# A change to a kernel

A Trainium2 kernel in Tile. Each change is traced through the code before it is run; then its result is given, and at the end why.

## The inputs

From the reference program:

~~~python
D_MODEL = 2048
BATCH = 1
SEQ = 256
DEPTH = 1
PLE_DIM = 256
M_HEADS = 4
M_QK_DIM = 128
M_V_DIM = 256
M_CONV = 4
M_CHUNK = 64
F_BIAS_LO = 3.0
F_BIAS_HI = 6.0
A_HEADS = 8
A_HEAD_DIM = 128
MOBA_BLOCK = 256
MOBA_TOPK = 3
A_QCHUNK = 16
ROPE_THETA = 500000.0
ROPE_DIM = A_HEAD_DIM // 4
D_FF = 4 * D_MODEL
EPS = 1e-6
M_QK_W = M_HEADS * M_QK_DIM
M_V_W = M_HEADS * M_V_DIM
A_W = A_HEADS * A_HEAD_DIM
SPLITS = (M_QK_W, M_QK_W, M_V_W, M_V_W, M_HEADS, M_HEADS, A_W, A_W, A_W, D_MODEL, D_MODEL)
IN_WIDTH = M_QK_W * 2 + M_V_W * 2 + M_HEADS * 2 + A_W * 3 + D_MODEL * 2
kernel_name = 'hybrid_mlstm_moba_block'
_first_inputs = setup_inputs
~~~

The reference program's inputs, by name, type and shape:

~~~text
x: float32 [1, 256, 2048]
p: float32 [1, 1, 256, 256]
positions: int32 [1, 256]
attn_norm: float32 [1, 2048]
w_in: float32 [1, 2048, 10248]
b_if: float32 [1, 2, 4]
conv_w: float32 [1, 4, 1024]
conv_b: float32 [1, 1024]
m_out_norm: float32 [1, 1024]
w_up_m: float32 [1, 1024, 2048]
w_up_a: float32 [1, 1024, 2048]
w_out: float32 [1, 2048, 2048]
mlp_norm: float32 [1, 2048]
w_ff1: float32 [1, 2048, 8192]
w_ff2: float32 [1, 8192, 2048]
ple_norm: float32 [1, 2048]
w_ple_gate: float32 [1, 2048, 2048]
w_ple_proj: float32 [1, 256, 2048]
final_norm: float32 [2048]
~~~

## The kernel

This version passes the check below.

~~~python
from contextlib import ExitStack
import numpy as np
import concourse.bass as bass
import concourse.tile as tile
from concourse import mybir
F32 = mybir.dt.float32
F32R = mybir.dt.float32r
I32 = mybir.dt.int32
AF = mybir.ActivationFunctionType
OP = mybir.AluOpType
AX = mybir.AxisListType
D = 2048
T = 256
FF = 8192
EPS = 1e-6
NEG = -3.0e38
MH, MQK, MV = 4, 128, 256
AH, DH = 8, 128
SCALE = 128 ** -0.5
OFF = dict(mq=0, mk=512, mv=1024, mo=2048, mi=3072, mf=3076, aq=3080, ak=4104, av=5128,
           gm=6152, ga=8200)
LOOK = 3
STAGE = 4
BEYOND = 0.4
HOP = 0.14
WARM = 10
ZBUFS = 6
C_G1, C_G2, C_G3, C_G4, C_CW, C_CB, C_MN, C_BIF = 0, 16, 32, 48, 64, 96, 104, 112
NCOL = 113
K_ID, K_CA, K_CB, K_FR, K_SG, NCON = 0, 128, 384, 768, 769, 770
def plan():
    g = []
    for n in range(2):
        g.append(("av", n))
    g += [("mq", 0), ("mk", 0), ("gate", 0), ("mv", 0), ("mv", 1), ("mo", 0), ("mo", 1)]
    for n in range(2):
        g += [("aq", n), ("ak", n)]
    for n in range(4):
        g += [("gm", n), ("um", n)]
    for n in range(4):
        g += [("ga", n), ("ua", n)]
    for n in range(4):
        g.append(("wo", n))
    for j in range(4):
        g += [("f1", 4 * j + n) for n in range(4)] + [("f2", 4 * j + n) for n in range(4)]
    for n in range(4):
        g += [("pp", n), ("pg", n)]
    return g
def pack_weights(w_in, w_up_m, w_up_a, w_out, w_ff1, w_ff2, w_pg, w_pp):
    def rows(w):
        return w.reshape(-1, 2, 128, 512).transpose(0, 2, 1, 3).reshape(-1, 128, 1024)
    def tiles(w):
        t = w.reshape(w.shape[0] // 128, 128, -1, 128).transpose(2, 0, 1, 3)
        return t.reshape(-1, 8, 128, 128).transpose(0, 2, 1, 3).reshape(-1, 128, 1024)
    out = []
    for name, n in plan():
        c = slice(512 * n, 512 * n + 512)
        if name == "gate":
            w = np.zeros((D, 128), np.float32)
            w[:, 0:4] = w_in[:, OFF["mi"]:OFF["mi"] + 4]
            w[:, 32:36] = w_in[:, OFF["mf"]:OFF["mf"] + 4]
        elif name in OFF:
            o = OFF[name] + 512 * n
            w = w_in[:, o:o + 512]
        elif name == "um":
            w = w_up_m[:, c]
        elif name == "ua":
            w = w_up_a[:, c]
        elif name == "wo":
            w = w_out[:, c]
        elif name == "f1":
            w = w_ff1[:, c]
        elif name == "f2":
            j, m = divmod(n, 4)
            w = w_ff2[2048 * j:2048 * j + 2048, 512 * m:512 * m + 512]
        elif name == "pg":
            w = w_pg[:, c]
        else:
            w = w_pp[:, c]
        out.append(rows(w) if name in ("av", "mv") else tiles(w))
    return np.concatenate(out)
class Block:
    def __init__(self, ctx, tc, aps):
        self.tc, self.nc, self.d = tc, tc.nc, aps
        E = ctx.enter_context
        self.cp = E(tc.tile_pool(name="const", bufs=1))
        self.sp = E(tc.tile_pool(name="stage", bufs=STAGE))
        self.wp = E(tc.tile_pool(name="w", bufs=LOOK + 1))
        self.bp = E(tc.tile_pool(name="blk", bufs=36))
        self.gp = E(tc.tile_pool(name="g4", bufs=11))
        self.tp = E(tc.tile_pool(name="tmp", bufs=2))
        self.ps = E(tc.tile_pool(name="ps", bufs=8, space=bass.MemoryType.PSUM))
        self.t = {"act": 0.0, "dve": 0.0, "pe": 0.0}
        self.when = {}
        self.last = 0.0
        self.forcing = False
        self.now = 0
        self.tasks = []
        self.done = set()
        self.open = 0
        self.inside = {}
        self.forced = []
        self.rest = None
    @staticmethod
    def span(ap):
        lo = ap.offset % ap.ap[0][0]
        return lo, lo + sum(st * (n - 1) for st, n in ap.ap[1:]) + 1
    def ready(self, *aps):
        r = 0.0
        for ap in aps:
            if hasattr(ap, "ap"):
                lo, hi = self.span(ap)
                for a, b, t in self.when.get(ap.name, ()):
                    if a < hi and lo < b:
                        r = max(r, t)
        return r
    def take(self, eng, cost, out, *ins):
        end = max(self.t[eng], self.ready(*ins)) + cost
        self.t[eng] = end
        lo, hi = self.span(out)
        old = self.when.get(out.name, ())
        self.when[out.name] = [w for w in old if not (lo <= w[0] and w[1] <= hi)]
        self.when[out.name].append((lo, hi, end + HOP))
        self.last = max(self.last, end + HOP)
    @staticmethod
    def n(ap):
        r = 1
        for s in ap.shape[1:]:
            r *= s
        return r
    def act(self, out, in_, func, **kw):
        aps = [v for v in kw.values() if hasattr(v, "ap")]
        self.take("act", (self.n(out) + 112 * (1 + len(aps))) / 1200, out, in_, *aps)
        self.nc.scalar.activation(out, in_, func, **kw)
    def copy(self, out, in_):
        self.take("act", (self.n(out) + 112) / 1200, out, in_)
        self.nc.scalar.copy(out, in_)
    def tcopy(self, out, in_):
        self.take("dve", (self.n(out) + 66) / 960, out, in_)
        self.nc.vector.tensor_copy(out, in_)
    def tt(self, out, a, b, op):
        self.take("dve", (self.n(out) + 66) / 960, out, a, b)
        self.nc.vector.tensor_tensor(out, a, b, op=op)
    def ts(self, out, a, s1, s2, op0, op1=None):
        self.take("dve", (self.n(out) + 66) / 960, out, a, s1, s2)
        if op1 is None:
            self.nc.vector.tensor_scalar(out, a, s1, None, op0)
        else:
            self.nc.vector.tensor_scalar(out, a, s1, s2, op0, op1)
    def stt(self, out, a, s, b, op0, op1):
        self.take("dve", (self.n(out) + 120) / 960, out, a, s, b)
        self.nc.vector.scalar_tensor_tensor(out, a, s, b, op0, op1)
    def scan(self, out, a, b, op0, op1):
        self.take("dve", (self.n(out) + 66) / 960, out, a, b)
        self.nc.vector.tensor_tensor_scan(out, a, b, 0.0, op0, op1)
    def rowmax(self, out, in_):
        self.take("dve", (self.n(in_) + 66) / 960, out, in_)
        self.nc.vector.reduce_max(out, in_, axis=AX.X)
    def shuffle(self, out, in_, mask):
        self.take("dve", (self.n(out) + 66) / 960, out, in_)
        self.nc.vector.stream_shuffle(out, in_, mask)
    def recip(self, out, in_):
        self.take("dve", (8 * self.n(out) + 66) / 960, out, in_)
        self.nc.vector.reciprocal(out, in_)
    def mm(self, out, lhsT, rhs, start=True, stop=True):
        passes = 1 if rhs.dtype == F32R else 4
        self.take("pe", passes * max(0.026, self.n(rhs) / 2400 + 0.0025), out, lhsT, rhs)
        self.nc.tensor.matmul(out, lhsT=lhsT, rhs=rhs, start=start, stop=stop)
    def flip(self, out, in_, ident):
        self.take("pe", 0.218, out, in_)
        self.nc.tensor.transpose(out, in_, ident)
    def spawn(self, gen, front=False):
        t = [gen, 0, 0.0]
        if front:
            self.tasks.insert(0, t)
        else:
            self.tasks.append(t)
    def advance(self, t):
        self.last = 0.0
        try:
            w = next(t[0])
            t[1] = self.now + (w or 0)
            if self.last:
                t[2] = self.last
        except StopIteration:
            self.tasks.remove(t)
    def side(self):
        lim = self.t["pe"] + BEYOND
        while True:
            busy = max(self.t["act"], self.t["dve"] + (1.14 if self.rest else 0.0))
            can = [t for t in self.tasks if t[1] <= self.now and t[2] <= lim]
            if busy >= lim or not can:
                return
            base = min(self.t["act"], self.t["dve"])
            self.advance(min(can, key=lambda t: max(t[2], base)))
            lim = self.t["pe"] + BEYOND
    def force(self, what):
        self.forced.append((self.now, what))
        assert self.tasks, what
        self.forcing = True
        for t in list(self.tasks):
            if t in self.tasks:
                self.advance(t)
        self.forcing = False
    def wait(self, *keys):
        while not all(k in self.done for k in keys):
            yield 1
    def settle(self, *aps):
        while self.ready(*aps) > self.t["pe"] and not self.forcing:
            yield 1
    def bank(self):
        while self.open >= 3:
            yield 1
        self.open += 1
        return self.new_bank()
    def enter(self, kind, limit=2):
        while self.inside.get(kind, 0) >= limit:
            yield 1
        self.inside[kind] = self.inside.get(kind, 0) + 1
    def leave(self, kind):
        self.inside[kind] -= 1
    def free(self):
        self.open -= 1
    def split(self, blk, src, gain=None):
        if gain is None:
            self.copy(blk[:, 0:T], src)
            self.tt(blk[:, T:], src, blk[:, 0:T].bitcast(F32), OP.subtract)
        else:
            self.act(blk[:, 0:T], src, AF.Copy, scale=gain)
            self.stt(blk[:, T:], src, gain, blk[:, 0:T].bitcast(F32), OP.mult, OP.subtract)
    def splits(self, blks, srcs, gains=None):
        prev = None
        for i in range(len(blks) + 1):
            if i < len(blks):
                b, s, g = blks[i], srcs[i], gains[i] if gains else None
                if g is None:
                    self.copy(b[:, 0:T], s)
                else:
                    self.act(b[:, 0:T], s, AF.Copy, scale=g)
            if prev is not None:
                b, s, g = prev
                if g is None:
                    self.tt(b[:, T:], s, b[:, 0:T].bitcast(F32), OP.subtract)
                else:
                    self.stt(b[:, T:], s, g, b[:, 0:T].bitcast(F32), OP.mult, OP.subtract)
            prev = (b, s, g)
            yield
    def blk(self):
        return self.bp.tile([128, 512], F32R, name="blk")
    def dma(self, i):
        if i >= self.nchunk:
            return
        t = self.sp.tile([128, 1024], F32, name="wst")
        self.stage[i] = t
        self.nc.sync.dma_start(out=t, in_=self.d["w"][i])
    def prep(self, i):
        if i >= self.nchunk:
            return
        s = self.stage.pop(i)
        h = self.wp.tile([128, 1024], F32R, name="wh")
        l = self.wp.tile([128, 1024], F32R, name="wl")
        self.t["act"] = max(self.t["act"], self.t["pe"])
        self.copy(h, s)
        self.w[i] = (h, l)
        self.rest = (l, s, h)
    def prep_rest(self, i):
        if self.rest:
            l, s, h = self.rest
            self.tt(l, s, h.bitcast(F32), OP.subtract)
            self.rest = None
            self.dma(i + STAGE)
    def load_x(self, q, a, b):
        self.nc.sync.dma_start(out=self.x[q][:, a:b], in_=self.d["x"][:, 4 * q + a:4 * q + b])
    def warm_up(self):
        t = self.ps.tile([128, 512], F32, name="acc")
        for _ in range(WARM):
            self.mm(t[:, 0:128], self.ones, self.ones)
    def xt(self, k):
        return self.x[k // 4][:, k % 4]
    def square_in(self, key, src):
        sq = self.tp.tile([128, T], F32, name="sq", bufs=3)
        self.act(sq, src, AF.Square)
        yield
        if key not in self.acc:
            self.acc[key] = self.tp.tile([128, T], F32, name="nacc", bufs=1)
            self.tcopy(self.acc[key], sq)
        else:
            self.tt(self.acc[key], self.acc[key], sq, OP.add)
        self.summed[key] = self.summed.get(key, 0) + 1
    def rsqrt(self, y, v):
        s = self.tp.tile(list(v.shape), F32, name="rs_s")
        self.act(s, v, AF.Sqrt)
        self.recip(y, s)
        self.stt(s, y, -0.5, y, OP.mult, OP.mult)
        self.tt(s, s, v, OP.mult)
        self.stt(y, s, 1.5, y, OP.add, OP.mult)
    def spread(self, col):
        rd = self.tp.tile([128, 2, 128], F32, name="rd", bufs=2)
        self.tt(rd, self.ident[:, None, :].broadcast_to([128, 2, 128]),
                col[:, :, None].broadcast_to([128, 2, 128]), OP.mult)
        return rd
    def stats(self, key):
        while self.summed.get(key, 0) < 16:
            yield 1
        acc = self.acc[key]
        yield from self.settle(acc)
        ps = yield from self.bank()
        for b in range(2):
            self.mm(ps[:, b:b + 1], acc[:, 128 * b:128 * b + 128], self.ones[:, 0:1])
        yield
        v = self.tp.tile([128, 2], F32, name="st_v")
        self.ts(v, ps[:, 0:2], 1.0 / D, EPS, OP.mult, OP.add)
        y = self.cp.tile([128, 2], F32, name=f"r{key}")
        self.rsqrt(y, v)
        self.rcol[key] = y
        rd = self.spread(y)
        yield
        yield from self.settle(rd)
        self.mm(ps[:, 256:512], self.ones, rd.rearrange("p b t -> p (b t)"))
        if key == 4:
            self.rb[key] = ps[:, 256:512]
            return
        yield
        rb = self.tp.tile([128, T], F32, name="rb")
        self.copy(rb, ps[:, 256:512])
        self.free()
        self.rb[key] = rb
        self.done.add(f"rb{key}")
    def by_token(self, g4, key):
        self.tt(g4, g4, self.rb[key][:, None, :].broadcast_to([128, 4, T]), OP.mult)
    def gather(self, dst, ps):
        lo = self.tp.tile([128, T], F32, name="lo", bufs=4)
        self.copy(lo, ps[:, T:512])
        self.tt(dst, ps[:, 0:T], lo, OP.add)
    def new4(self):
        return self.gp.tile([128, 4, T], F32, name="g4")
    def evac_v(self, name, n, ps):
        for b in range(2):
            t = self.bp.tile([128, 512], F32, name="blk")
            self.copy(t, ps[b])
            self.val[name, n, b] = t
        self.spawn(self.scale_v(name, n), front=True)
    def evac(self, name, n, m, ps):
        if name == "gate":
            g = self.tp.tile([128, T], F32, name="gates", bufs=1)[0:36]
            lo = self.tp.tile([128, T], F32, name="lo", bufs=4)
            self.copy(lo[0:36], ps[0:36, T:512])
            self.tt(g, ps[0:36, 0:T], lo[0:36], OP.add)
            self.spawn(self.gates(g), front=True)
        elif name in ("wo", "f2"):
            k = 4 * (n % 4) + m
            x = self.xt(k)
            self.tt(x, x, ps[:, 0:T], OP.add)
            self.tt(x, x, ps[:, T:512], OP.add)
            if name == "wo":
                self.spawn(self.next_operand(2, C_G2, k), front=True)
            elif n >= 12:
                self.spawn(self.next_operand(3, C_G3, k), front=True)
        elif name in ("f1", "pg"):
            while self.inside.get("z", 0) >= ZBUFS:
                self.force((name, n, m))
            self.inside["z"] = self.inside.get("z", 0) + 1
            z = self.tp.tile([128, T], F32, name="z", bufs=ZBUFS)
            self.gather(z, ps)
            self.spawn((self.hidden if name == "f1" else self.ple)(4 * n + m, z), front=True)
        else:
            if m == 0:
                self.val[name, n] = self.new4()
            g4 = self.val[name, n]
            if name == "pp":
                self.copy(g4[:, m], ps[:, 0:T])
            else:
                self.gather(g4[:, m], ps)
            if name == "ua":
                self.spawn(self.merge_a(n, m), front=True)
            elif m == 3 and name != "pp":
                self.spawn({"mq": self.conv, "mk": self.conv, "aq": self.rope, "ak": self.rope,
                            "mo": self.sigm, "gm": self.sigm, "ga": self.sigm,
                            "um": self.merge_m}[name](name, n))
    def col(self, c):
        return self.cols[:, c:c + 1]
    def first_stats(self):
        for k in range(16):
            yield from self.square_in(1, self.xt(k))
            yield
        yield from self.stats(1)
    def halves(self, blk, src, gain=None):
        if gain is None:
            self.copy(blk[:, 0:T], src)
            yield
            self.tt(blk[:, T:], src, blk[:, 0:T].bitcast(F32), OP.subtract)
        else:
            self.act(blk[:, 0:T], src, AF.Copy, scale=gain)
            yield
            self.stt(blk[:, T:], src, gain, blk[:, 0:T].bitcast(F32), OP.mult, OP.subtract)
    def next_operand(self, key, gain, k):
        blk = self.blk()
        yield from self.halves(blk, self.xt(k), self.col(gain + k))
        self.opd[f"u{key}"][k] = blk
        yield
        yield from self.square_in(key, self.xt(k))
        if k == 15:
            yield
            yield from self.stats(key)
    def hidden(self, k, z):
        yield from self.wait("rb2")
        self.tt(z, z, self.rb[2], OP.mult)
        self.stt(z, z, 0.0, z, OP.max, OP.mult)
        yield
        blk = self.blk()
        yield from self.halves(blk, z)
        self.inside["z"] -= 1
        self.opd["hid", k // 16][k % 16] = blk
    def tables(self):
        yield 5
        tab = self.new4()
        pos = tab[0:32, 0].bitcast(I32)
        self.nc.sync.dma_start(out=pos, in_=self.d["pos"].broadcast_to([32, T]))
        yield 2
        ang, n = tab[0:32, 1], tab[0:32, 2]
        self.tcopy(ang, pos)
        self.ts(ang, ang, self.con[0:32, K_FR:K_FR + 1], None, OP.mult)
        self.ts(n, ang, float(np.float32(1.0 / (2.0 * np.pi))), 12582912.0, OP.mult, OP.add)
        self.ts(n, n, -12582912.0, None, OP.add)
        yield
        c1, c2, c3 = 6.25, 0.03125, 0.0019350051879882812
        for c in (c1, c2, c3, 2.0 * np.pi - c1 - c2 - c3):
            self.stt(ang, n, -float(c), ang, OP.mult, OP.add)
        yield
        pi = float(np.nextafter(np.float32(np.pi), np.float32(0)))
        self.ts(ang, ang, pi, -pi, OP.min, OP.max)
        self.sin = self.cp.tile([32, T], F32, name="sin")
        self.cos = self.cp.tile([32, T], F32, name="cos")
        self.act(self.sin, ang, AF.Sin)
        self.act(n, ang, AF.Sin, scale=0.5)
        self.act(n, n, AF.Square)
        self.ts(self.cos, n, -2.0, 1.0, OP.mult, OP.add)
        self.ts(self.sin, self.sin, self.con[0:32, K_SG:K_SG + 1], None, OP.mult)
        self.done.add("rot")
    def scale_v(self, name, n):
        yield from self.wait("rb1")
        for b in range(2):
            t = self.val[name, n, b]
            self.act(t, t, AF.Copy, scale=self.rcol[1][:, b:b + 1])
            yield
        self.done.add(f"{name}{n}")
    def rope(self, name, n):
        yield from self.wait("rb1", "rot")
        g4 = self.val[name, n]
        self.by_token(g4, 1)
        yield
        r = g4[0:32]
        sh = self.new4()[0:32]
        mask = [(i + 16) % 32 for i in range(32)]
        self.shuffle(sh, r, mask)
        yield
        self.tt(sh, sh, self.sin[:, None, :].broadcast_to([32, 4, T]), OP.mult)
        yield
        self.tt(r, r, self.cos[:, None, :].broadcast_to([32, 4, T]), OP.mult)
        yield
        self.tt(r, r, sh, OP.add)
        self.done.add(f"{name}{n}")
        if name == "ak":
            for h in range(4 * n, 4 * n + 4):
                self.spawn(self.attend(h))
    def sigm(self, name, n):
        yield from self.wait("rb1")
        self.by_token(self.val[name, n], 1)
        yield
        yield from self.wait("mem")
        self.act(self.val[name, n], self.val[name, n], AF.Sigmoid)
        self.done.add(f"{name}{n}")
    def conv(self, name, n):
        yield from self.wait("rb1")
        g4 = self.val[name, n]
        self.by_token(g4, 1)
        yield
        a4 = self.new4()
        t0 = 0 if name == "mq" else 4
        w = lambda m, j: self.col(C_CW + 4 * (t0 + m) + j)
        for m in range(4):
            self.act(a4[:, m], g4[:, m], AF.Identity, scale=w(m, 3), bias=self.col(C_CB + t0 + m))
        yield
        for m in range(4):
            for s in (1, 2, 3):
                self.stt(a4[:, m, s:], g4[:, m, 0:T - s], w(m, 3 - s), a4[:, m, s:], OP.mult, OP.add)
            yield
        self.act(g4, a4, AF.Sigmoid)
        yield
        self.stt(a4.rearrange("p m t -> p (m t)"), a4.rearrange("p m t -> p (m t)"),
                 1.0 if name == "mq" else SCALE, g4.rearrange("p m t -> p (m t)"),
                 OP.mult, OP.mult)
        self.val[name, n] = a4
        self.done.add(name)
    def gates(self, g):
        yield from self.wait("rb1", "mq", "mk")
        rows = self.new4()
        self.tt(g, g, self.rb[1][0:36], OP.mult)
        yield
        self.nc.scalar.preload_act_table_set("natural_log_exp_and_others")
        ii, ff, ab, F = (rows[0:4, k] for k in range(4))
        self.act(ii, g[0:4], AF.Identity, bias=self.cols[0:4, C_BIF:C_BIF + 1])
        self.act(ff, g[32:36], AF.Identity, bias=self.cols[32:36, C_BIF:C_BIF + 1])
        yield
        self.act(ab, ff, AF.Abs)
        self.act(ab, ab, AF.Exp, scale=-1.0)
        self.act(ab, ab, AF.Ln, bias=1.0)
        yield
        self.stt(ab, ff, 0.0, ab, OP.min, OP.subtract)
        self.scan(F, self.ones4, ab, OP.mult, OP.add)
        u, M = ii, ff
        self.tt(u, ii, F, OP.subtract)
        yield
        self.scan(M, u, u, OP.max, OP.max)
        self.tt(F, F, M, OP.add)
        self.ts(M, M, -1.0, None, OP.mult)
        yield
        yield from self.settle(u, F)
        ps = yield from self.bank()
        for b in range(2):
            c = slice(128 * b, 128 * b + 128)
            self.flip(ps[:, 4 * b:4 * b + 4], u[:, c], self.ident[0:4, 0:4])
            self.flip(ps[:, 8 + 4 * b:12 + 4 * b], F[:, c], self.ident[0:4, 0:4])
        yield
        self.ucol = self.cp.tile([128, 8], F32, name="ucol")
        self.emcol = self.cp.tile([128, 8], F32, name="emcol")
        self.tcopy(self.ucol, ps[:, 0:8])
        self.act(self.emcol, ps[:, 8:16], AF.Exp, scale=-1.0)
        self.free()
        self.nM = M
        self.den = self.cp.tile([128, 8], F32, name="den")
        self.msq = self.cp.tile([128, 8], F32, name="msq")
        self.num = {}
        for h in range(MH):
            self.spawn(self.memory(h))
        self.spawn(self.read_out())
    def memory(self, h):
        yield from self.wait("mv0" if h < 2 else "mv1")
        yield from self.enter("mem")
        q, k = self.val["mq", 0][:, h], self.val["mk", 0][:, h]
        yield from self.settle(self.nM, q, k)
        bc = yield from self.bank()
        self.mm(bc[:, 0:256], self.ident[0:4, h:h + 1].broadcast_to([4, 128]), self.nM)
        yield
        dm = self.tp.tile([128, 384], F32, name="dm")
        self.tt(dm[:, 0:256], bc[:, 0:256], self.maskA, OP.add)
        self.tt(dm[:, 256:384], bc[:, 128:256], self.maskA[:, 0:128], OP.add)
        self.free()
        yield
        self.act(dm[:, 0:256], dm[:, 0:256], AF.Exp, bias=self.ucol[:, h:h + 1])
        self.act(dm[:, 256:384], dm[:, 256:384], AF.Exp, bias=self.ucol[:, 4 + h:5 + h])
        st = yield from self.bank()
        self.mm(st[:, 0:256], k[:, 0:128], q)
        self.mm(st[:, 256:384], k[:, 128:256], q[:, 128:256])
        yield
        self.tt(dm, st[:, 0:384], dm, OP.mult)
        self.free()
        yield
        yield from self.settle(dm)
        nm = yield from self.bank()
        v = [self.val["mv", h // 2, b] for b in range(2)]
        for f in range(2):
            c = slice(256 * (h % 2) + 128 * f, 256 * (h % 2) + 128 * f + 128)
            self.mm(nm[:, 256 * f:256 * f + 256], v[0][:, c], dm[:, 0:256], stop=False)
            self.mm(nm[:, 256 * f + 128:256 * f + 256], v[1][:, c], dm[:, 256:384], start=False)
        d = yield from self.bank()
        one = self.ones[:, 0:1]
        self.mm(d[:, 0:1], dm[:, 0:128], one)
        self.mm(d[:, 1:2], dm[:, 128:256], one, stop=False)
        self.mm(d[:, 1:2], dm[:, 256:384], one, start=False)
        yield
        sq = self.tp.tile([128, 512], F32, name="nsq")
        self.act(sq, nm, AF.Square)
        nu = self.bp.tile([128, 512], F32, name="blk")
        self.tcopy(nu, nm)
        self.num[h] = nu
        self.free()
        yield
        self.tt(sq[:, 0:256], sq[:, 0:256], sq[:, 256:512], OP.add)
        yield
        yield from self.settle(sq)
        for b in range(2):
            self.mm(d[:, 2 + b:3 + b], sq[:, 128 * b:128 * b + 128], one)
        yield
        self.tcopy(self.den[:, 2 * h:2 * h + 2], d[:, 0:2])
        self.tcopy(self.msq[:, 2 * h:2 * h + 2], d[:, 2:4])
        self.free()
        self.done.add(f"mem{h}")
        self.leave("mem")
    def read_out(self):
        yield from self.wait(*[f"mem{h}" for h in range(MH)])
        w = lambda k: self.tp.tile([128, 8], F32, name=k, bufs=1)
        nd, t, rr = w("ro_n"), w("ro_t"), w("ro_r")
        self.act(nd, self.den, AF.Abs)
        self.tt(nd.rearrange("p (h b) -> p h b", b=2), nd.rearrange("p (h b) -> p h b", b=2),
                self.emcol.rearrange("p (b h) -> p h b", b=2), OP.max)
        self.ts(nd, nd, 3.0e38, None, OP.min)
        self.recip(nd, nd)
        self.stt(t, self.msq, 1.0 / MV, nd, OP.mult, OP.mult)
        self.tt(t, t, nd, OP.mult)
        self.ts(t, t, EPS, None, OP.add)
        self.rsqrt(rr, t)
        self.tt(rr, rr, nd, OP.mult)
        self.done.add("mem")
        yield
        yield from self.wait("mo0", "mo1")
        for h in range(MH):
            rd = self.spread(rr[:, 2 * h:2 * h + 2])
            yield
            yield from self.settle(rd)
            ps = yield from self.bank()
            self.mm(ps[:, 0:256], self.ones, rd.rearrange("p b t -> p (b t)"))
            yield
            for f in range(2):
                k = 2 * h + f
                a = self.tp.tile([128, T], F32, name="hmt", bufs=2)
                self.stt(a, self.num[h][:, 256 * f:256 * f + 256], self.col(C_MN + k),
                         ps[:, 0:256], OP.mult, OP.mult)
                self.tt(a, a, self.val["mo", k // 4][:, k % 4], OP.mult)
                self.opd["hm"][k] = self.blk()
                self.split(self.opd["hm"][k], a)
                if f:
                    self.free()
                yield
    def attend(self, h):
        n, m = divmod(h, 4)
        q, k = self.val["aq", n][:, m], self.val["ak", n][:, m]
        yield from self.enter("att")
        yield from self.settle(q, k)
        ps = yield from self.bank()
        self.mm(ps[:, 0:128], q[:, 0:128], k[:, 0:128])
        self.mm(ps[:, 128:384], q[:, 128:256], k)
        yield
        s = self.tp.tile([128, 384], F32, name="as")
        self.tt(s, ps[:, 0:384], self.maskB, OP.add)
        self.free()
        mx = self.tp.tile([128, 4], F32, name="amx")
        self.rowmax(mx[:, 0:1], s[:, 0:128])
        self.rowmax(mx[:, 1:2], s[:, 128:384])
        self.ts(mx[:, 0:2], mx[:, 0:2], -SCALE, None, OP.mult)
        yield
        for b, c in enumerate((slice(0, 128), slice(128, 384))):
            self.act(s[:, c], s[:, c], AF.Exp, scale=SCALE, bias=mx[:, b:b + 1],
                     accum_out=mx[:, 2 + b:3 + b])
        yield
        self.recip(mx[:, 2:4], mx[:, 2:4])
        self.ts(s[:, 0:128], s[:, 0:128], mx[:, 2:3], None, OP.mult)
        self.ts(s[:, 128:384], s[:, 128:384], mx[:, 3:4], None, OP.mult)
        yield
        yield from self.settle(s)
        tr = yield from self.bank()
        for b in range(3):
            c = slice(128 * b, 128 * b + 128)
            self.flip(tr[:, c], s[:, c], self.ident)
        yield
        pt = self.tp.tile([128, 384], F32, name="apt")
        self.copy(pt, tr[:, 0:384])
        self.free()
        yield
        yield from self.settle(pt)
        o = yield from self.bank()
        c = slice(128 * m, 128 * m + 128)
        self.mm(o[:, 0:256], self.val["av", n, 0][:, c], pt[:, 0:256], stop=False)
        self.mm(o[:, 128:256], self.val["av", n, 1][:, c], pt[:, 256:384], start=False)
        yield
        self.opd["ha"][h] = self.blk()
        self.split(self.opd["ha"][h], o[:, 0:T])
        self.free()
        self.leave("att")
    def merge_m(self, name, n):
        yield from self.wait(f"gm{n}")
        m4 = self.val["um", n]
        self.tt(m4, m4, self.val.pop(("gm", n)), OP.mult)
        self.done.add(f"um{n}")
    def merge_a(self, n, m):
        yield from self.wait(f"ga{n}", f"um{n}")
        a = self.val["ua", n][:, m]
        self.tt(a, a, self.val["ga", n][:, m], OP.mult)
        self.tt(a, a, self.val["um", n][:, m], OP.add)
        yield
        blk = self.blk()
        yield from self.halves(blk, a)
        self.opd["mg"][4 * n + m] = blk
    def ple(self, k, z):
        yield from self.wait("rb3")
        self.tt(z, z, self.rb[3], OP.mult)
        yield
        self.act(z, z, AF.Sigmoid)
        yield
        x = self.xt(k)
        self.tt(z, z, self.val["pp", k // 4][:, k % 4], OP.mult)
        self.tt(x, x, z, OP.add)
        self.inside["z"] -= 1
        yield
        yield from self.square_in(4, x)
        self.act(x, x, AF.Copy, scale=self.col(C_G4 + k))
    def load_p(self):
        pin = self.new4()
        self.nc.sync.dma_start(out=pin[:, 0:2], in_=self.d["p"])
        yield 4
        for k in range(2):
            self.opd["p"][k] = self.blk()
            self.split(self.opd["p"][k], pin[:, k])
            yield
    def operand(self, name, n):
        return {"um": "hm", "ua": "ha", "wo": "mg", "f1": "u2", "f2": ("hid", n // 4),
                "pg": "u3", "pp": "p"}.get(name, "u1")
    @staticmethod
    def depth(name):
        return {"um": 8, "ua": 8, "pp": 2}.get(name, 16)
    def units(self, name, c):
        if name in ("av", "mv"):
            return [(0, 2 * c), (0, 2 * c + 1)]
        return [divmod(8 * c + u, self.depth(name)) for u in range(8)]
    def new_bank(self):
        return self.ps.tile([128, 512], F32, name="acc")
    def run(self):
        nc, d = self.nc, self.d
        groups = plan()
        chunks = []
        for name, n in groups:
            c = {"gate": 2, "um": 4, "ua": 4, "pp": 1}.get(name, 8)
            chunks += [(name, n, i, c) for i in range(c)]
        self.nchunk = len(chunks)
        assert self.nchunk == d["w"].shape[0]
        self.stage, self.w, self.val, self.acc, self.rb, self.rcol = {}, {}, {}, {}, {}, {}
        self.summed = {}
        self.opd = {k: {} for k in ("u1", "u2", "u3", "hm", "ha", "mg", "p")}
        for j in range(4):
            self.opd["hid", j] = {}
        self.ones = self.cp.tile([128, 128], F32, name="ones")
        nc.vector.memset(self.ones, 1.0)
        self.warm_up()
        nc.scalar.preload_act_table_set("sqrt_and_others")
        self.x = {q: self.new4() for q in range(4)}
        t = self.sp.tile([128, 1024], F32, name="wst")
        self.stage[0] = t
        self.load_x(0, 0, 1)
        self.cols = self.cp.tile([128, NCOL], F32, name="cols")
        nc.scalar.dma_start(out=self.cols, in_=d["cols"])
        nc.sync.dma_start(out=t[:, 0:512], in_=d["w"][0][:, 0:512])
        self.load_x(0, 1, 2)
        nc.sync.dma_start(out=t[:, 512:1024], in_=d["w"][0][:, 512:1024])
        self.load_x(0, 2, 4)
        for q in range(1, 4):
            self.dma(q)
            self.load_x(q, 0, 4)
        self.con = self.cp.tile([128, NCON], F32, name="con")
        self.ident = self.con[:, K_ID:K_ID + 128]
        self.maskA = self.con[:, K_CA:K_CA + 256]
        self.maskB = self.con[:, K_CB:K_CB + 384]
        self.ones4 = self.cp.tile([4, T], F32, name="ones4")
        nc.vector.memset(self.ones4, 1.0)
        def load_u(k):
            self.opd["u1"][k] = self.blk()
            self.split(self.opd["u1"][k], self.xt(k), self.col(C_G1 + k))
        s, h, l = self.stage.pop(0), *(self.wp.tile([128, 1024], F32R, name=k) for k in ("wh", "wl"))
        self.w[0] = (h, l)
        for k in range(2):
            load_u(k)
            c = slice(512 * k, 512 * k + 512)
            self.copy(h[:, c], s[:, c])
            self.tt(l[:, c], s[:, c], h[:, c].bitcast(F32), OP.subtract)
        self.dma(STAGE)
        for i in range(1, LOOK):
            self.prep(i)
            load_u(2 * i)
            self.prep_rest(i)
            load_u(2 * i + 1)
        self.spawn(self.first_stats())
        self.spawn(self.tables())
        banks = {}
        for i, (name, n, c, nch) in enumerate(chunks):
            self.now = i
            if 2 * i + 7 < 16:
                load_u(2 * i + 6)
                load_u(2 * i + 7)
            if c == 0 and name == "ua":
                self.x[n] = self.new4()
                self.load_x(n, 0, 4)
            if i == 2:
                nc.sync.dma_start(out=self.con, in_=d["con"])
            if c == 0 and (name, n) == ("f2", 8):
                self.spawn(self.load_p())
            self.prep(i + LOOK)
            h, l = self.w.pop(i)
            src = self.opd[self.operand(name, n)]
            units, out = self.units(name, c), []
            for m, k in units:
                while k not in src:
                    self.force((name, n, c))
            if name in ("av", "mv"):
                if c == 0:
                    banks = [self.new_bank() for _ in range(2)]
                order = [(u, p, b) for u in range(2) for p in range(3) for b in range(2)]
                if c == nch - 1:
                    order = [(u, p, b) for b in range(2) for u in range(2) for p in range(3)]
                for u, p, b in order:
                    k = units[u][1]
                    wt = (h, h, l)[p][:, 512 * u:512 * u + 512]
                    o = T * (p == 1) + 128 * b
                    self.mm(banks[b], src[k][:, o:o + 128], wt, start=k == 0 and p == 0,
                            stop=k == 15 and p == 2)
                if c == nch - 1:
                    out.append((self.evac_v, name, n, banks))
            else:
                nk = self.depth(name)
                for u, (m, k) in enumerate(units):
                    if k == 0:
                        ps = self.new_bank()
                    wc = slice(128 * u, 128 * u + 128)
                    a = src[k]
                    if name == "pp":
                        self.mm(ps[:, 0:T], h[:, wc], a[:, 0:T], start=k == 0, stop=False)
                        self.mm(ps[:, 0:T], h[:, wc], a[:, T:], start=False, stop=False)
                    else:
                        self.mm(ps, h[:, wc], a, start=k == 0, stop=False)
                    self.mm(ps[:, 0:T], l[:, wc], a[:, 0:T], start=False, stop=k == nk - 1)
                    if k == nk - 1:
                        out.append((self.evac, name, n, m, ps))
            self.side()
            self.prep_rest(i + LOOK)
            for f, *args in out:
                f(*args)
        while self.tasks:
            self.force("end")
        self.finish()
    def finish(self):
        self.forcing = True
        for _ in self.stats(4):
            pass
        for k, n in ((0, 1), (1, 1), (2, 2), (4, 4), (8, 4), (12, 4)):
            t = self.x[k // 4][:, k % 4:k % 4 + n]
            self.tt(t, t, self.rb[4][:, None, :].broadcast_to([128, n, T]), OP.mult)
            self.nc.sync.dma_start(out=self.d["out"][:, k:k + n], in_=t)
def body(tc, aps):
    with ExitStack() as ctx:
        b = Block(ctx, tc, aps)
        ctx.enter_context(tc.manual_schedule())
        b.run()
        return b
def lay_out(x, p, positions, attn_norm, w_in, b_if, conv_w, conv_b, m_out_norm, w_up_m, w_up_a,
            w_out, mlp_norm, w_ff1, w_ff2, ple_norm, w_ple_gate, w_ple_proj, final_norm):
    f = np.float32
    tiles = lambda v: np.asarray(v).reshape(-1, 128).T
    feat = lambda a: np.ascontiguousarray(
        np.asarray(a).T.reshape(-1, 128, T).transpose(1, 0, 2))
    bif = np.zeros((128, 1), f)
    bif[0:4, 0] = np.asarray(b_if)[0, 0]
    bif[32:36, 0] = np.asarray(b_if)[0, 1]
    cw = np.asarray(conv_w)[0].reshape(4, 8, 128).transpose(2, 1, 0).reshape(128, 32)
    cols = np.concatenate([tiles(attn_norm), tiles(mlp_norm), tiles(ple_norm), tiles(final_norm),
                           cw, tiles(conv_b), tiles(m_out_norm), bif], axis=1)
    con = np.zeros((128, NCON), f)
    con[:, K_ID:K_ID + 128] = np.eye(128, dtype=f)
    i = np.arange(128)
    con[:, K_CA:K_CA + 128][i[None, :] < i[:, None]] = NEG
    con[:, K_CB:K_CB + 128][i[None, :] > i[:, None]] = NEG
    con[:, K_CB + 256:K_CB + 384][i[None, :] > i[:, None]] = NEG
    con[0:32, K_FR] = f(500000.0) ** (-(np.arange(32) % 16).astype(f) * f(2.0) / f(32.0))
    con[0:16, K_SG], con[16:32, K_SG] = -1.0, 1.0
    c = np.ascontiguousarray
    return {
        "x": feat(np.asarray(x)[0]), "p": feat(np.asarray(p)[0, 0]),
        "pos": c(np.asarray(positions).reshape(1, T)), "cols": c(cols), "con": con,
        "w": pack_weights(*[np.asarray(w)[0] for w in (w_in, w_up_m, w_up_a, w_out, w_ff1, w_ff2,
                                                       w_ple_gate, w_ple_proj)]),
    }
def kernel(**inputs):
    import concourse.bacc as _bacc
    import concourse.tile as _tile
    from concourse.bass_utils import run_bass_kernel_spmd as _run
    nc = _bacc.Bacc("TRN2", target_bir_lowering=False, num_devices=1)
    arrays = lay_out(**inputs)
    aps = {n: nc.dram_tensor(n, a.shape, mybir.dt.from_np(a.dtype), kind="ExternalInput").ap()
           for n, a in arrays.items()}
    aps["out"] = nc.dram_tensor("out_0_dram", (128, 16, T), F32, kind="ExternalOutput").ap()
    with _tile.TileContext(nc) as tc:
        body(tc, aps)
    r = _run(nc, [arrays], core_ids=[0])
    out = np.asarray(r.results[0]["out_0_dram"])
    return np.ascontiguousarray(out.transpose(1, 0, 2).reshape(D, T).T)[None]
~~~

## The check

Each version is built for the chip and then run in the instruction-level simulator with its race detector on. The run must end, and the outputs must be finite and agree with the reference within bounds. A version can fail by a data race, a semaphore race, a deadlock, NaN or inf, wrong values, a read of memory that it has not written, or a refusal by the build. The simulator fills memory that was never written with NaN and refuses most reads of bytes that still belong to an earlier tile. Tile gives a tile its slot at its first write; tiles of one tag take their slots in the order in which the code first writes them, while other ready work may be reordered; a deadlock over slots is found when the kernel is built. The race detector takes semaphore waits and drains, with what follows from them, as order. Queue order serves between TensorE's matmuls and transposes, except in the row-tile case below; on another engine it does not order a compute instruction's write after an earlier compute instruction's read, whatever the distance. It also counts as data races, when nothing orders them, two engines on one PSUM bank and 32-partition quadrant, reads included; two matmuls from different row tiles of one tiling mode into one bank and quadrant; and two Pool instructions in which different Q7 cores both read or both write the same 16 partitions, the cores being counted from each operand's start partition. A wait on an engine's compute instruction covers its earlier compute instructions. Most reads of SBUF or PSUM bytes last written under another tensor's name are refused, padding included.

## Change 1, to the kernel above

~~~diff
--- before.py
+++ after.py
@@ -20,7 +20,7 @@
 OFF = dict(mq=0, mk=512, mv=1024, mo=2048, mi=3072, mf=3076, aq=3080, ak=4104, av=5128,
            gm=6152, ga=8200)
 LOOK = 3
-STAGE = 4
+STAGE = 3
 BEYOND = 0.4
 HOP = 0.14
 WARM = 10
@@ -78,7 +78,8 @@
         else:
             w = w_pp[:, c]
         out.append(rows(w) if name in ("av", "mv") else tiles(w))
-    return np.concatenate(out)
+    a = np.concatenate(out)
+    return np.ascontiguousarray(a.reshape(-1, 2, 128, 1024).transpose(0, 2, 1, 3))
 class Block:
     def __init__(self, ctx, tc, aps):
         self.tc, self.nc, self.d = tc, tc.nc, aps
@@ -86,8 +87,8 @@
         self.cp = E(tc.tile_pool(name="const", bufs=1))
         self.sp = E(tc.tile_pool(name="stage", bufs=STAGE))
         self.wp = E(tc.tile_pool(name="w", bufs=LOOK + 1))
-        self.bp = E(tc.tile_pool(name="blk", bufs=36))
-        self.gp = E(tc.tile_pool(name="g4", bufs=11))
+        self.bp = E(tc.tile_pool(name="blk", bufs=35))
+        self.gp = E(tc.tile_pool(name="g4", bufs=10))
         self.tp = E(tc.tile_pool(name="tmp", bufs=2))
         self.ps = E(tc.tile_pool(name="ps", bufs=8, space=bass.MemoryType.PSUM))
         self.t = {"act": 0.0, "dve": 0.0, "pe": 0.0}
@@ -228,47 +229,38 @@
         else:
             self.act(blk[:, 0:T], src, AF.Copy, scale=gain)
             self.stt(blk[:, T:], src, gain, blk[:, 0:T].bitcast(F32), OP.mult, OP.subtract)
-    def splits(self, blks, srcs, gains=None):
-        prev = None
-        for i in range(len(blks) + 1):
-            if i < len(blks):
-                b, s, g = blks[i], srcs[i], gains[i] if gains else None
-                if g is None:
-                    self.copy(b[:, 0:T], s)
-                else:
-                    self.act(b[:, 0:T], s, AF.Copy, scale=g)
-            if prev is not None:
-                b, s, g = prev
-                if g is None:
-                    self.tt(b[:, T:], s, b[:, 0:T].bitcast(F32), OP.subtract)
-                else:
-                    self.stt(b[:, T:], s, g, b[:, 0:T].bitcast(F32), OP.mult, OP.subtract)
-            prev = (b, s, g)
-            yield
     def blk(self):
         return self.bp.tile([128, 512], F32R, name="blk")
-    def dma(self, i):
+    def dma(self, p):
+        if 2 * p >= self.nchunk:
+            return
+        t = self.sp.tile([128, 2, 1024], F32, name="wst")
+        self.stage[p] = t
+        if p:
+            self.nc.sync.dma_start(out=t, in_=self.d["w"][p])
+    def load_w(self, p, a, b):
+        t = self.stage[p].rearrange("p c n -> p (c n)")
+        src = self.d["w"][p].rearrange("p c n -> p (c n)")
+        self.nc.sync.dma_start(out=t[:, a:b], in_=src[:, a:b])
+    def prep(self, i, parts=1):
         if i >= self.nchunk:
             return
-        t = self.sp.tile([128, 1024], F32, name="wst")
-        self.stage[i] = t
-        self.nc.sync.dma_start(out=t, in_=self.d["w"][i])
-    def prep(self, i):
-        if i >= self.nchunk:
-            return
-        s = self.stage.pop(i)
+        s = self.stage[i // 2][:, i % 2]
         h = self.wp.tile([128, 1024], F32R, name="wh")
         l = self.wp.tile([128, 1024], F32R, name="wl")
-        self.t["act"] = max(self.t["act"], self.t["pe"])
-        self.copy(h, s)
         self.w[i] = (h, l)
         self.rest = (l, s, h)
+        self.t["act"] = max(self.t["act"], self.t["pe"])
+        if parts == 1:
+            self.copy(h, s)
     def prep_rest(self, i):
         if self.rest:
             l, s, h = self.rest
             self.tt(l, s, h.bitcast(F32), OP.subtract)
             self.rest = None
-            self.dma(i + STAGE)
+            if i % 2:
+                del self.stage[i // 2]
+                self.dma(i // 2 + STAGE)
     def load_x(self, q, a, b):
         self.nc.sync.dma_start(out=self.x[q][:, a:b], in_=self.d["x"][:, 4 * q + a:4 * q + b])
     def warm_up(self):
@@ -686,6 +678,8 @@
         self.tt(z, z, self.rb[3], OP.mult)
         yield
         self.act(z, z, AF.Sigmoid)
+        if k == 15:
+            self.nc.scalar.preload_act_table_set("sqrt_and_others")
         yield
         x = self.xt(k)
         self.tt(z, z, self.val["pp", k // 4][:, k % 4], OP.mult)
@@ -722,7 +716,7 @@
             c = {"gate": 2, "um": 4, "ua": 4, "pp": 1}.get(name, 8)
             chunks += [(name, n, i, c) for i in range(c)]
         self.nchunk = len(chunks)
-        assert self.nchunk == d["w"].shape[0]
+        assert self.nchunk == 2 * d["w"].shape[0]
         self.stage, self.w, self.val, self.acc, self.rb, self.rcol = {}, {}, {}, {}, {}, {}
         self.summed = {}
         self.opd = {k: {} for k in ("u1", "u2", "u3", "hm", "ha", "mg", "p")}
@@ -733,18 +727,19 @@
         self.warm_up()
         nc.scalar.preload_act_table_set("sqrt_and_others")
         self.x = {q: self.new4() for q in range(4)}
-        t = self.sp.tile([128, 1024], F32, name="wst")
-        self.stage[0] = t
+        self.dma(0)
         self.load_x(0, 0, 1)
         self.cols = self.cp.tile([128, NCOL], F32, name="cols")
         nc.scalar.dma_start(out=self.cols, in_=d["cols"])
-        nc.sync.dma_start(out=t[:, 0:512], in_=d["w"][0][:, 0:512])
+        self.load_w(0, 0, 512)
         self.load_x(0, 1, 2)
-        nc.sync.dma_start(out=t[:, 512:1024], in_=d["w"][0][:, 512:1024])
+        self.load_w(0, 512, 1024)
         self.load_x(0, 2, 4)
+        self.load_w(0, 1024, 2048)
         for q in range(1, 4):
-            self.dma(q)
             self.load_x(q, 0, 4)
+            if q < STAGE:
+                self.dma(q)
         self.con = self.cp.tile([128, NCON], F32, name="con")
         self.ident = self.con[:, K_ID:K_ID + 128]
         self.maskA = self.con[:, K_CA:K_CA + 256]
@@ -754,14 +749,14 @@
         def load_u(k):
             self.opd["u1"][k] = self.blk()
             self.split(self.opd["u1"][k], self.xt(k), self.col(C_G1 + k))
-        s, h, l = self.stage.pop(0), *(self.wp.tile([128, 1024], F32R, name=k) for k in ("wh", "wl"))
-        self.w[0] = (h, l)
+        self.prep(0, 2)
+        l, s, h = self.rest
+        self.rest = None
         for k in range(2):
             load_u(k)
             c = slice(512 * k, 512 * k + 512)
             self.copy(h[:, c], s[:, c])
             self.tt(l[:, c], s[:, c], h[:, c].bitcast(F32), OP.subtract)
-        self.dma(STAGE)
         for i in range(1, LOOK):
             self.prep(i)
             load_u(2 * i)
~~~

### Trace

1. Hunks in order.
 - `STAGE` goes from 4 to 3.
 - `pack_weights` returns the chunks in pairs, `[pairs, 128, 2, 1024]`.
 - `blk` bufs go from 36 to 35, and `g4` bufs from 11 to 10.
 - `splits` is removed. `dma(p)` loads a pair into a `[128, 2, 1024]` `wst` tile, and `load_w` loads part of one.
 - `prep` slices the pair and takes `parts`. `prep_rest` drops the pair and issues the next DMA on odd chunks.
 - `ple` gains an activation-table preload at `k == 15`.
 - The count assert and the prologue follow the pair layout.

2. Chunk count. av 16, mq 8, mk 8, gate 2, mv 16 and mo 16 make 66. aq and ak add 32, giving 98. gm and um add 48, ga and ua 48, wo 32, f1 and f2 256, pp 4 and pg 32. The total is 518, which is even, so the array has 259 pairs. `assert self.nchunk == 2 * d["w"].shape[0]` holds and `reshape(-1, 2, 128, 1024)` is exact.

3. Pair DMA. Are all the bytes written before `prep` reads them? For pair 0, `dma(0)` only makes the tile; `load_w` writes 0:512, 512:1024 and 1024:2048, which is all 2048 columns. Pairs 1 and 2 come from the `q` loop (`q < STAGE`). `prep_rest(1)` deletes pair 0 and calls `dma(3)`; `prep_rest(3)` calls `dma(4)`; chunk 515 asks for pair 260, and `2 * p >= self.nchunk` returns. Chunk i reads `self.stage[i // 2][:, i % 2]`, matching the packing. When `dma(3)` is emitted, pair 0's two readers (the copy to `h` and the subtract to `l`) are already emitted, so the slot wait points backwards. This closes.

4. `prep(0, 2)` skips the copy and sets `rest`; the prologue unpacks `l, s, h = self.rest` and clears it, then writes both halves of `h` and `l`. Chunk 1's rest gets its own tuple. Nothing is left unwritten. `splits` has no caller in the printed code. The preload in `ple` only changes the active table; the Trainium skill says a load is normally placed before an activation that needs one, so a later function from another set gets its load.

5. Space, in bytes with 32-byte padding.
 - const: ones 512, cols 480, con 3104, ones4 1024, four `r` columns 128, sin and cos 2048, four 8-wide tiles 128; total 7424.
 - stage 3 x 8192 = 24576. wh and wl 32768. blk 35 x 2048 = 71680. g4 10 x 4096 = 40960.
 - tmp: sq 3072, nacc 1024, rs_s 64, rd 2048, st_v 64, rb 2048, lo 4096, gates 1024, z 6144, dm 3072, nsq 4096, ro 96, hmt 2048, as 3072, amx 64, apt 3072; total 35104.
 - Sum 212512. The skill's SBUF page gives about 208 KiB usable, which is 212992. It fits with about 300 bytes left, so the cuts in `blk` and `g4` help to pay for the larger stage. Any small builder constants are not shown.

6. Are 10 `g4` slots enough? Early on there are x 4, tab 1, mq, mk and their two `a4`: 9 even if nothing has died. Around attention: mo0, mo1, aq0, ak0, aq1, ak1 and one `sh` make 7, with `mq`, `mk` and `rows` normally dead after `memory`. At ua1: um0 to um3, ga0, ua0, ga1, ua1, x0 and x1 make 10 if merge 0 is late, though it normally ended four or more chunks before. No count above 10 is found.

7. Are 35 `blk` slots enough? Live tiles by phase:
 - Memory: u1 16, av 4, mv 4, num 4 = 28.
 - Read-out and attention: u1 16, hm 8, ha up to 8, with av0 dead after head 3's matmuls; about 32 at the end.
 - f1 and f2: u2 16, hid 16, p 2 = 34.
 - The merge, where `plan` gives `ga0 ua0 ga1 ua1 ga2 ua2 ga3 ua3`. hm is dead after um3. `u1` is the operand of `ga`, so all 16 are needed until ga3. `ha` is the operand of `ua`, so all 8 are needed until ua3. `merge_a` makes one `mg` block per (n, m); after ua2 there are 12.
 The sum is 16 + 8 + 12 = 36. The old pool had exactly 36; the new one has 35. The block without a slot is `mg[11]`, from n = 2, m = 3.

8. Could a slot come free before `mg[11]` is first written? The mg tiles have their last readers in wo. ha's last readers are in ua3. u1[0]'s last reader is ga3 with m = 3, k = 0. By `divmod(8 * c + u, 16)` that is chunk 6 of ga3. So the write must wait for a matmul of ga3's chunk 6.

9. When is that write emitted? `self.spawn(self.merge_a(n, m), front=True)` runs at the end of ua2's last chunk. ga2's `sigm` was spawned four chunks earlier and needs about 1.1 us of DVE and 0.9 us of ACT. A chunk lasts about 2.6 us on PE, and the prep takes about 0.95 us of ACT and 1.14 us of DVE, leaving about 1.5 us each for `side`. `wait(f"ga{n}", f"um{n}")` is therefore met. `merge_a` needs two short `tt`, one yield, then `halves`, whose first write is `self.copy(blk[:, 0:T], src)` on ACT. It is expected in chunk 0 or 1 of ga3, since little other side work is pending.

10. Does that wait close a cycle? Behind this ACT copy stand the `self.copy(h, s)` of later preps. `prep(i + LOOK)` with LOOK = 3 emits ga3 chunk 6's `h` at chunk 3, after the stalled copy on ACT. PE cannot run chunk 6 without that `h`; u1[0] is not released without chunk 6; the ACT copy cannot run without the slot. `ctx.enter_context(tc.manual_schedule())` suggests that the written order stands; its internals are not printed. If the builder moved later ACT work ahead, the cycle could be avoided, and this is the remaining doubt.

11. Weighing. The pair layout, prologue and space total close. The 36-tile demand on 35 `blk` slots in ga3 is fixed by `plan` and by the readers; only the emission point of `mg[11]` depends on the time model, and it would have to slip by about three chunks to escape. The forecast is a slot deadlock around ga3, found when the kernel is built.

Verdict before the run: it deadlocks (chance of passing: 10 in 100).

### Result

The version deadlocked.

~~~text
DeadlockException: Deadlock detected!
Tile blk_4987 (needed by I-4988, InstTensorCopy from kernel.py::138) is waiting for a slot of tag 'blk' (without tag= or offset=, a tile's tag is its name) of pool 'blk' (bufs=35); all of that tag's slots are held by blk_117, blk_122, blk_130, blk_136, blk_142, blk_146, blk_149, blk_152, blk_175, blk_178, blk_197, blk_200, blk_222, blk_225, blk_244, blk_247, blk_2666, blk_2729, blk_2905, blk_3002, blk_3126, blk_3248, blk_3324, blk_3409, blk_4361, blk_4363, blk_4365, blk_4367, blk_4671, blk_4673, blk_4675, blk_4677, blk_4981, blk_4983, blk_4985.
Tile wst_5019 (needed by I-5020, InstDMACopy from kernel.py::240) is waiting for a slot of tag 'wst' (without tag= or offset=, a tile's tag is its name) of pool 'stage' (bufs=3); all of that tag's slots are held by wst_4850, wst_4906, wst_4960.
If the tiles on a line above must be live at the same time, raise bufs= for their tag or give some of them another tag.
  line 873, in kernel: with _tile.TileContext(nc) as tc:
~~~

## Trying a fix

Steps 7 to 10 found it: `blk_4987` is `mg[11]`, and its 35 holders are 16 `u1`, 8 `ha` and 11 `mg` blocks; `wst_5019` is likely only queued behind. A 36th slot costs 2048 bytes, about 1,700 beyond step 5's spare. Halving the four `lo` slots pays without reordering emission.

~~~diff
--- before.py
+++ after.py
@@ -88,5 +88,5 @@
         self.sp = E(tc.tile_pool(name="stage", bufs=STAGE))
         self.wp = E(tc.tile_pool(name="w", bufs=LOOK + 1))
-        self.bp = E(tc.tile_pool(name="blk", bufs=35))
+        self.bp = E(tc.tile_pool(name="blk", bufs=36))
         self.gp = E(tc.tile_pool(name="g4", bufs=10))
         self.tp = E(tc.tile_pool(name="tmp", bufs=2))
@@ -322,5 +322,5 @@
         self.tt(g4, g4, self.rb[key][:, None, :].broadcast_to([128, 4, T]), OP.mult)
     def gather(self, dst, ps):
-        lo = self.tp.tile([128, T], F32, name="lo", bufs=4)
+        lo = self.tp.tile([128, T], F32, name="lo", bufs=2)
         self.copy(lo, ps[:, T:512])
         self.tt(dst, ps[:, 0:T], lo, OP.add)
@@ -336,5 +336,5 @@
         if name == "gate":
             g = self.tp.tile([128, T], F32, name="gates", bufs=1)[0:36]
-            lo = self.tp.tile([128, T], F32, name="lo", bufs=4)
+            lo = self.tp.tile([128, T], F32, name="lo", bufs=2)
             self.copy(lo[0:36], ps[0:36, T:512])
             self.tt(g, ps[0:36, 0:T], lo[0:36], OP.add)
~~~

The merge then has 36 slots for 36 live blocks, and the f1 and f2 phases need 34. The total stays at 212512 bytes. Each `lo` copy is followed at once by its only reader, so its slot wait points backwards at two slots as well. Emission order is unchanged, so `g4` counts up to ga3 stand; later ones look smaller. What remains is the tight space and a fault hidden after ga3. Chance of passing: 90 in 100.

The patched version passed the check.

The run confirms that 36 `blk` slots and two `lo` slots build and pass; the patched version was not run on a chip. The patch cures the fault, but gives up the change's `blk` cut and two slots of ACT run-ahead in `gather`. "`blk_4987` is `mg[11]`" is too firm: `mg[8]` is more likely, with the same count. `ZBUFS = 5` with three `lo` slots would also save 2048 bytes, untested.

## Why change 1 failed

A tile needs a free slot of its tag at its first write, and tiles of one tag are first written in code order, so a later release cannot help when it depends on work queued behind that write in an order that the builder keeps, as under `manual_schedule`. The slot rule comes from the check's text. Before the change `bufs=36` protected the merge exactly: its demand was already 36, with no slot to spare.

On a chip. The build stops while the instructions are being ordered, so no program exists and nothing reaches a chip.

The trace in hindsight. The forecast was right. Steps 7, 8 and 10 decided it: 36 live blocks against 35 slots, and the first release waits for a matmul whose weight copy stands behind the write that lacks a slot.

Step 7's name for the block, `mg[11]`, is not borne out. The ids 4981, 4983, 4985 and 4987 show the four copies of n = 2 emitted back to back, and `front=True` puts the later m first in the list from which `side` takes the first of equals, so the block without a slot is more likely `mg[8]`. The count of 36 and the cycle do not change with the name. Step 5's total recounts to 212512 bytes, and the patched version, which has the same total, fits.

Step 9 rested on the kernel's time model and step 10 on the unprinted `manual_schedule`. The first run settles both doubts: the write came too early for ga3 to free a slot, and the builder did not move later ACT work ahead of it. The wait on the stage tile fits step 10's cycle.

Step 3 speaks of pair 0's "two readers". They are two kinds of reader: the prologue emits two copies and two subtracts for chunk 0 and one of each for chunk 1. All six come before `dma(3)`, so the step's conclusion stands.

Step 6 counts "one `sh`" although several `rope` tasks can be open. The patched version keeps 10 `g4` slots and passed, so they suffice in this emission order.

To carry over. When a change trims a pool's `bufs` to pay for another buffer, count the live tiles of that tag at the busiest phase, and ask whether the first release depends on work queued behind the write that lacks a slot.
